# A change to a kernel

A Trainium2 kernel in Tile. Each change is traced through the code before it is run; then its result is given, and at the end why.

## The inputs

From the reference program:

~~~python
D_MODEL = 2048
BATCH = 1
SEQ = 256
DEPTH = 1
HEAD_DIM = 128
N_ATTN_HEADS = 8
ATTN_WIDTH = N_ATTN_HEADS * HEAD_DIM
CONV_CHANNELS = D_MODEL - ATTN_WIDTH
CONV_GROUPS = 8
MIX_WIDTH = ATTN_WIDTH + CONV_CHANNELS
IN_COLS = 3 * ATTN_WIDTH + 2 * CONV_CHANNELS
MOBA_BLOCK = 256
MOBA_TOPK = 3
Q_CHUNK = 64
CONV_WIDTH = 31
D_FF = 4 * D_MODEL
RMS_EPS = 1e-6
LN_EPS = 1e-5
DEPTH_2 = 2
GRID_W = 64
CTX_LEN = 256
HALF_DIM = HEAD_DIM // 2
AXIS_FREQS = HEAD_DIM // 4
ROPE_THETA = 10000.0
N_HEADS_A = 8
N_KV_A = 2
N_HEADS_B = 8
N_KV_B = 2
G_A = N_HEADS_A // N_KV_A
G_B = N_HEADS_B // N_KV_B
Q_BLOCK = 128
WINDOW = 128
BAND = Q_BLOCK + 2 * WINDOW
ATTN_SCALE = HEAD_DIM ** -0.5
NEG_INF = -1e30
Q_W = (N_HEADS_A + N_HEADS_B) * HEAD_DIM
KV_A_W = N_KV_A * HEAD_DIM
KV_B_W = N_KV_B * HEAD_DIM
KV_W = 2 * KV_A_W + 2 * KV_B_W
ATTN_WIDTH_2 = Q_W
EVEN_IN = Q_W + KV_W + ATTN_WIDTH_2
POOL_WIDTH = D_MODEL
POOL_SIZES = (2, 4, 8, 16)
N_POOL_GROUPS = len(POOL_SIZES)
EPS = 1e-6
def setup_inputs(seed=0):
    out = dict(first_inputs(seed))
    for name, value in second_inputs(seed + 1).items():
        if name != "x":
            out[name + "_2"] = value
    return out
def setup_inputs(seed=0):
    import zlib
    import numpy as np
    out = dict(_drawn_inputs(seed))
    spreads = {}
    factors = {'g_mix_pre': 2.945,
     'b_glu': 3.598,
     'ln_conv_g': 3.406,
     'ln_conv_b': 4.214,
     'g_mix_post': 3.649,
     'g_ffn_pre': 4.186,
     'g_ffn_post': 4.714,
     'ev_mod_b_2': 3.235,
     'ev_pre_g_2': 5.105,
     'ev_post_g_2': 22.478,
     'ev_q_norm_2': 8.0,
     'ev_k_norm_2': 8.0,
     'ev_sink_2': 8.0,
     'od_mod_b_2': 4.494,
     'od_pre_g_2': 4.745,
     'od_post_g_2': 23.053,
     'od_pool_scale_2': 3.255}
    for name, (base, spread) in spreads.items():
        noise = np.random.default_rng([zlib.crc32(name.encode()), seed]).standard_normal(out[name].shape)
        drawn = base * np.exp(spread * noise) if base else spread * noise
        out[name] = __import__('jax').numpy.asarray(drawn.astype(out[name].dtype))
    for name, factor in factors.items():
        out[name] = (out[name] * factor).astype(out[name].dtype)
    return out
~~~

## The kernel

This version passes the check below. Parts that the changes do not touch are left out, as marked.

~~~python
import math
from contextlib import ExitStack
import numpy as np
import concourse.bass as bass
import concourse.tile as tile
from concourse import mybir
from concourse._compat import with_exitstack
F32 = mybir.dt.float32
F32R = mybir.dt.float32r
BF16 = mybir.dt.bfloat16
AF = mybir.ActivationFunctionType
OP = mybir.AluOpType
AX = mybir.AxisListType
P = 128
S = 256
KT = 16
DH = 128
SCALE = DH ** -0.5
N_TAPS = 31
PAD = N_TAPS - 1
POOLS = (2, 4, 8, 16)
PCOLS = [
# ... lines 23 to 27 left out
POFF = {}
# ... lines 29 to 32 left out
PTOT = _o
class WUnit:
    def __init__(self, src, pe, post=None, side=None):
        self.src, self.pe, self.post, self.side = src, pe, post, side
class Call:
    def __init__(self, fn, flush=True):
        self.fn, self.flush = fn, flush
@with_exitstack
def tile_net(ctx: ExitStack, tc: tile.TileContext, xT, ctxT, prm, cst, cstb,
# ... lines 42 to 45 left out
    big = ctx.enter_context(tc.tile_pool(name="big", bufs=1))
    wraw = ctx.enter_context(tc.tile_pool(name="wraw", bufs=RAWB))
    wsp = ctx.enter_context(tc.tile_pool(name="wsp", bufs=HLB))
    tp = ctx.enter_context(tc.tile_pool(name="tp", bufs=4))
    sm = ctx.enter_context(tc.tile_pool(name="sm", bufs=2))
    psm = ctx.enter_context(tc.tile_pool(name="psm", bufs=4, space=bass.MemoryType.PSUM))
    pss = ctx.enter_context(tc.tile_pool(name="pss", bufs=2, space=bass.MemoryType.PSUM))
    pst = ctx.enter_context(tc.tile_pool(name="pst", bufs=1, space=bass.MemoryType.PSUM))
    psv = ctx.enter_context(tc.tile_pool(name="psv", bufs=1, space=bass.MemoryType.PSUM))
    drm = ctx.enter_context(tc.tile_pool(name="drm", bufs=1, space=bass.MemoryType.DRAM))
    ctx.enter_context(tc.manual_schedule())
    hT = big.tile([P, KT, S], F32, name="hT")
    G = big.tile([P, KT, S], F32, name="G")
    opA = (big.tile([P, KT, S], F32R, name="Ahi"), big.tile([P, KT, S], F32R, name="Alo"))
    opB = (big.tile([P, KT, S], F32R, name="Bhi"), big.tile([P, KT, S], F32R, name="Blo"))
    prmt = big.tile([P, PTOT], F32, name="prmt")
    cstt = big.tile([P, 128 + 512], F32, name="cstt")
    cstbt = big.tile([P, 128 + 1024], BF16, name="cstbt")
    ones = big.tile([P, P], F32, name="ones")
    eps6 = big.tile([P, 1], F32, name="eps6")
    eps5 = big.tile([P, 1], F32, name="eps5")
    def par(n, i=None, j=None):
        o, e = POFF[n]
        if i is None:
            return prmt[:, o:e]
        return prmt[:, o + i:o + (i + 1 if j is None else j)]
# ... lines 72 to 82 left out
    def bc2(t):
        return t[:, None, :].to_broadcast([P, 2, S])
    def tmp(name="t"):
        return tp.tile([P, 2, S], F32, tag="t", name=name)
    bg = []
    side = []
    st = {"credit": 0.0, "rate": 0.0}
    def pump(amount):
        st["credit"] = min(st["credit"] + amount, 4.0)
        while bg and st["credit"] > 0:
            c, f = bg.pop(0)
            st["credit"] -= c
            f()
    def flush_bg():
        while bg:
            bg.pop(0)[1]()
        st["credit"] = 0.0
    def add_side(gen, delay=0):
        side.append([delay, gen])
    def step_sides():
        for s in list(side):
            if s[0] > 0:
                s[0] -= 1
                continue
            try:
                s[0] = next(s[1]) or 0
            except StopIteration:
                side.remove(s)
    def drain_sides():
        while side:
            step_sides()
# ... lines 114 to 116 left out
    def load_to(n):
        while ptr["load"] <= min(n, len(units) - 1):
            i = ptr["load"]
            raws[i] = wraw.tile([P, 1024], F32, tag="raw", name="raw")
            nc.sync.dma_start(raws[i], units[i].src)
            ptr["load"] += 1
    def split_upto(n):
        while ptr["split"] <= min(n, len(units) - 1):
            i = ptr["split"]
            load_to(i)
            r = raws.pop(i)
            hi = wsp.tile([P, 1024], F32R, tag="hi", name="hi")
            lo = wsp.tile([P, 1024], F32R, tag="lo", name="lo")
            a.activation(hi, r, AF.Copy)
            v.tensor_sub(lo, r, hi)
            splits[i] = (hi, lo)
            ptr["split"] += 1
    def rstd_from(acc, name, n=2048.0):
        ps = pst.tile([P, S], F32, tag="st", name="ps_" + name)
        pe.matmul(ps, ones, acc[:, 0], start=True, stop=False)
        pe.matmul(ps, ones, acc[:, 1], start=False, stop=True)
        sd = sm.tile([P, S], F32, tag="sd", name="sd_" + name, bufs=1)
        a.activation(sd, ps, AF.Sqrt, scale=1.0 / n, bias=eps6)
        r = sm.tile([P, S], F32, tag="rstd", name="r_" + name)
        v.reciprocal(r, sd)
        return r
    def split_to(dst, idx, src):
        a.activation(dst[0][:, idx], src, AF.Copy)
        v.tensor_sub(dst[1][:, idx], src, dst[0][:, idx])
    def mm_half(ps, hi, lo, X, k0, first, last, n=8):
        for j in range(n):
            pe.matmul(ps, hi[:, j], X[0][:, k0 + j], start=first and j == 0, stop=False)
            pe.matmul(ps, hi[:, j], X[1][:, k0 + j], start=False, stop=False)
        for j in range(n):
            pe.matmul(ps, lo[:, j], X[0][:, k0 + j], start=False, stop=last and j == n - 1)
    def kn8(t):
        return t.rearrange("p (k n) -> p k n", k=8)
    def gemm_pairs(W, X, tiles, evac, h0=0, ramp=False):
        items = []
        i0 = 0
        if ramp:
            box = {}
            def part(q, h):
                def f(hi, lo):
                    if h == 0:
                        box[q] = psm.tile([P, 2, S], F32, tag="mm", name="mmr")
                    mm_half(box[q][:, 0], kn8(hi), kn8(lo), X, 8 * h, h == 0, h == 1)
                return f
            def fin(q):
                def f():
                    evac(q // 2, box[q][:, 0:1], q % 2)
                return f
            for h in range(2):
                for q in range(4):
                    items.append(WUnit(W[tiles[q], h0 + h], part(q, h), fin(q) if h else None))
            i0 = 2
        for i in range(i0, len(tiles) // 2):
            box2 = {}
            for q in range(2):
                for h in range(2):
                    def f(hi, lo, q=q, h=h, box2=box2):
                        if q == 0 and h == 0:
                            box2["ps"] = psm.tile([P, 2, S], F32, tag="mm", name="mm")
                        mm_half(box2["ps"][:, q], kn8(hi), kn8(lo), X, 8 * h, h == 0, h == 1)
                    def post(i=i, box2=box2):
                        evac(i, box2["ps"], None)
                    items.append(WUnit(W[tiles[2 * i + q], h0 + h], f,
                                       post if (q == 1 and h == 1) else None))
        return items
    def rng(i, q):
        return slice(2 * i, 2 * i + 2) if q is None else slice(2 * i + q, 2 * i + q + 1)
    items = []
    pools = {}
    def open_pool(name):
        def f():
            cm = tc.tile_pool(name=name, bufs=1)
            pools[name] = (cm, cm.__enter__())
        return Call(f, False)
    def close_pool(name):
        def f():
            pools[name][0].__exit__(None, None, None)
        return Call(f, False)
    def pool(name):
        return pools[name][1]
    z = {}
    def start():
# ... lines 203 to 208 left out
        for n, shp in (("V", [P, 2, 1024]), ("hp", [P, 8, PAD + S]), ("y", [P, 8, S])):
            z[n] = p1.tile(shp, F32, name=n)
        v.memset(z["hp"][:, :, 0:PAD], 0.0)
        z["hbg"] = sm.tile([P, 8], F32, tag="hbg", name="hbg", bufs=1)
# ... lines 213 to 219 left out
        acc = sm.tile([P, 2, S], F32, tag="acc", name="acc_x", bufs=1)
# ... lines 221 to 228 left out
    def x_stats():
        acc = z["acc_x"]
        z["rx"] = rstd_from(acc, "x")
        ps = pst.tile([P, 2], F32, tag="st", name="ps_xt")
        for t in range(2):
            for j in range(2):
                pe.matmul(ps[:, t:t + 1], acc[:, j, t * P:(t + 1) * P], ones[:, 0:1], start=j == 0, stop=j == 1)
        z["rxt"] = sm.tile([P, 2], F32, tag="rxt", name="rxt", bufs=1)
        a.activation(z["rxt"], ps, AF.Sqrt, scale=1.0 / 2048.0, bias=eps6)
        v.reciprocal(z["rxt"], z["rxt"])
    def conv_taps(c0):
        hp, y = z["hp"], z["y"]
        wo = POFF["w_dw"][0]
        def tap(c, j):
            def f():
                w = prmt[:, wo + c * N_TAPS + j:wo + c * N_TAPS + j + 1]
                if j == 0:
                    v.tensor_scalar(y[:, c], hp[:, c, 0:S], w, par("b_dw", c), op0=OP.mult, op1=OP.add)
                else:
                    v.scalar_tensor_tensor(y[:, c], hp[:, c, j:j + S], w, y[:, c], op0=OP.mult, op1=OP.add)
            return f
# ... lines 250 to 252 left out
    def u_evac(i, ps, q):
        t = tmp("ut")
        v.tensor_tensor(t, ps, bc2(z["rx"]), op=OP.mult)
        sg = tmp("us")
        a.activation(sg[:, 0], t[:, 1], AF.Tanh, scale=0.5, bias=z["hbg"][:, i:i + 1])
        a.activation(sg[:, 0], sg[:, 0], AF.Copy, scale=0.5, bias=0.5)
        v.scalar_tensor_tensor(z["hp"][:, i, PAD:], t[:, 0], par("b_glu", i), sg[:, 0], op0=OP.add, op1=OP.mult)
        if i % 2 == 1:
            conv_taps(i - 1)
    def v_units(blk):
        box = {}
        res = []
        for u in range(8):
            def f(hi, lo, u=u):
                if u == 0:
                    box["ps"] = [psm.tile([P, 512], F32, tag="mm", name="mmv") for _ in range(2)]
                h3, l3 = (t.rearrange("p (k n) -> p k n", k=2) for t in (hi, lo))
                for j in range(2):
                    k = 2 * u + j
                    for t in range(2):
                        sl = slice(t * P, (t + 1) * P)
                        ps = box["ps"][t]
                        pe.matmul(ps, opA[0][:, k, sl], h3[:, j], start=k == 0, stop=False)
                        pe.matmul(ps, opA[0][:, k, sl], l3[:, j], start=False, stop=False)
                        pe.matmul(ps, opA[1][:, k, sl], h3[:, j], start=False, stop=k == KT - 1)
            def post():
                for t in range(2):
                    a.activation(z["V"][:, t, blk * 512:(blk + 1) * 512], box["ps"][t], AF.Copy,
                                 scale=z["rxt"][:, t:t + 1])
                if blk == 1:
                    z["v1"] = True
            res.append(WUnit(w_v[blk, u], f, post if u == 7 else None))
        return res
    def attn1(h, q, k, hh):
        slope = 2.0 ** (-(h + 1))
        sc = pss.tile([P, 2, S], F32, tag="sc", name="sc")
# ... lines 289 to 292 left out
        m = sm.tile([P, 4], F32, tag="m", name="m", bufs=4)
# ... lines 294 to 304 left out
        pt = pst.tile([P, 3, P], F32, tag="st", name="pt")
# ... lines 306 to 313 left out
        V = z["V"]
        pv = psv.tile([P, S], F32, tag="pv", name="pv")
# ... lines 316 to 320 left out
    def qk_evac(i, ps, q):
        pr, isk = i // 2, i % 2
        t = pool("p1").tile([P, 2, S], F32, tag="k" if isk else "q", name="qk", bufs=2)
# ... lines 324 to 334 left out
    def ln_conv():
        y = z["y"]
        sq = z["hp"]
        def tree(src, acc):
            v.tensor_add(acc, src[:, 0:2], src[:, 2:4])
            v.tensor_add(acc, acc, src[:, 4:6])
            v.tensor_add(acc, acc, src[:, 6:8])
        def ssum(acc):
            ps = pst.tile([P, S], F32, tag="st", name="ps_ln")
            pe.matmul(ps, ones, acc[:, 0], start=True, stop=False)
            pe.matmul(ps, ones, acc[:, 1], start=False, stop=True)
            return ps
        acc = sm.tile([P, 2, S], F32, tag="acc", name="lna", bufs=1)
# ... lines 348 to 350 left out
        mu = sm.tile([P, S], F32, tag="sd", name="mu", bufs=1)
# ... lines 352 to 355 left out
        acc2 = sm.tile([P, 2, S], F32, tag="acc", name="lnb", bufs=1)
# ... lines 357 to 359 left out
        sd = sm.tile([P, S], F32, tag="sd", name="sdl", bufs=1)
        a.activation(sd, ps, AF.Sqrt, scale=1.0 / 1024.0, bias=eps5)
        r = sm.tile([P, S], F32, tag="rstd", name="rl")
# ... lines 363 to 375 left out
    def out_half_units(h):
        res = []
        for i in range(8):
            box = {}
            for q in range(2):
                def f(hi, lo, q=q, box=box):
                    if q == 0:
                        box["ps"] = psm.tile([P, 2, S], F32, tag="mm", name="mmo")
                    mm_half(box["ps"][:, q], kn8(hi), kn8(lo), opB, 8 * h, True, True)
                def post(i=i, box=box):
                    Gi = G[:, 2 * i:2 * i + 2]
                    if h == 0:
                        a.activation(Gi, box["ps"], AF.Copy)
                    else:
                        v.tensor_add(Gi, Gi, box["ps"])
                        post_sq(i, Gi, Gi, par("g_mix_post"))
                res.append(WUnit(w_out[2 * i + q, h], f, post if q == 1 else None))
        return res
    def post_sq(i, src, dst, g, q=None):
        if i == 0 and not q:
            z["acc"] = sm.tile([P, 2, S], F32, tag="acc", name="acc", bufs=1)
        if q is None:
            if i == 0:
                a.activation(z["acc"], src, AF.Square)
            else:
                t = tmp("sq")
                a.activation(t, src, AF.Square)
                v.tensor_add(z["acc"], z["acc"], t)
            for j in range(2):
                a.activation(dst[:, j], src[:, j], AF.Copy, scale=g[:, 2 * i + j:2 * i + j + 1])
        else:
            if i == 0:
                a.activation(z["acc"][:, q], src[:, 0], AF.Square)
            else:
                t = tmp("sq")
                a.activation(t[:, 0], src[:, 0], AF.Square)
                v.tensor_add(z["acc"][:, q], z["acc"][:, q], t[:, 0])
            a.activation(dst[:, 0], src[:, 0], AF.Copy, scale=g[:, 2 * i + q:2 * i + q + 1])
    def mix_post():
        r = rstd_from(z["acc"], "mix")
        g = par("g_ffn_pre")
        for j in range(8):
            sl = slice(2 * j, 2 * j + 2)
            t = tmp("mt")
            v.tensor_tensor(t, G[:, sl], bc2(r), op=OP.mult)
            v.tensor_add(hT[:, sl], hT[:, sl], t)
            for k in (2 * j, 2 * j + 1):
                a.activation(opA[0][:, k], hT[:, k], AF.Copy, scale=g[:, k:k + 1])
                v.scalar_tensor_tensor(opA[1][:, k], hT[:, k], g[:, k:k + 1], opA[0][:, k],
                                       op0=OP.mult, op1=OP.subtract)
            a.activation(G[:, sl], hT[:, sl], AF.Square)
    def h_stats():
        acc = sm.tile([P, 2, S], F32, tag="acc", name="acc_h", bufs=1)
        v.tensor_add(acc, G[:, 0:2], G[:, 2:4])
        for j in range(2, 8):
            v.tensor_add(acc, acc, G[:, 2 * j:2 * j + 2])
        z["rh"] = rstd_from(acc, "h")
    def rate(x):
        return Call(lambda: st.update(rate=x), False)
    items.append(open_pool("p1"))
    items.append(Call(start, False))
    items.append(rate(1.15))
    u_tiles = [t for i in range(8) for t in (i, 8 + i)]
    uu = gemm_pairs(w_in[16:32], opA, u_tiles, u_evac)
    items += uu[:2] + [Call(x_stats, False)] + uu[2:]
    items += v_units(0)
    qk_tiles = [t for i in range(4) for t in (2 * i, 2 * i + 1, 8 + 2 * i, 9 + 2 * i)]
    items += gemm_pairs(w_in[0:16], opA, qk_tiles, qk_evac)
    items += v_units(1)
    half0 = out_half_units(0)
    def start_ln():
        drain_sides()
        bg.append((1.0, lambda: add_side(ln_conv())))
    items.append(Call(start_ln))
    items += half0
    def end_ln():
        flush_bg()
        drain_sides()
    items.append(Call(end_ln))
    items += out_half_units(1)
    items.append(Call(mix_post))
    items.append(close_pool("p1"))
    mods = {}
    def silu_cols(name, dst):
        t = sm.tile([P, 16], F32, tag="sc16", name="sc16")
        a.activation(t, par(name), AF.Tanh, scale=0.5)
        v.scalar_tensor_tensor(dst, t, 1.0, par(name), op0=OP.add, op1=OP.mult)
        v.tensor_scalar(dst, dst, 0.5, None, op0=OP.mult)
    def mod_jobs(W, grp, who, pname, key, mbn, nbuf):
        hold = {}
        seq = [(b, k) for b in range(2) for k in range(KT)]
        def load(n):
            if n < len(seq):
                b, k = seq[n]
                t = pool(pname).tile([P, 1024], F32, tag="mraw", name="mraw", bufs=nbuf)
                o = grp * 2048 + b * 1024
                nc.gpsimd.dma_start(t, W[k * P:(k + 1) * P, o:o + 1024])
                hold[n] = t
        def unit(n):
            def f():
                b, k = seq[n]
                if n == 0:
                    for w in who:
                        mods[key, w, grp] = big.tile([P, 16], F32, name=f"mc_{key}_{w}_{grp}")
                    for q in range(nbuf):
                        load(q)
                t = hold.pop(n)
                for w in who:
                    if k == 0:
                        hold[w] = pool(pname).tile([P, 1024], F32, tag="macc" + w, name="macc")
                    ac = hold[w]
                    s = z["silu_" + w][:, k:k + 1]
                    if k == 0:
                        v.tensor_scalar(ac, t, s, None, op0=OP.mult)
                    else:
                        v.scalar_tensor_tensor(ac, t, s, ac, op0=OP.mult, op1=OP.add)
                load(n + nbuf)
                if k == KT - 1:
                    for w in who:
                        add_side(fin(w, b, hold[w]), 1)
            return f
        def fin(w, b, ac):
            ps = pst.tile([P, 512], F32, tag="st", name="ps_mod")
            for q in range(2):
                pe.matmul(ps[32 * q:32 * q + 32, :], ones[:, 0:32], ac[:, 512 * q:512 * q + 512],
                          start=True, stop=True)
            row = tp.tile([P, 512], F32, tag="t", name="mrow")
            a.activation(row[0:64], ps[0:64], AF.Copy)
            d = drm.tile([2, 512], F32, name=f"md_{key}_{w}_{grp}_{b}")
            nc.gpsimd.dma_start(d, row[0:64:32, :])
            col = mods[key, w, grp]
            nc.gpsimd.dma_start(col[:, 8 * b:8 * b + 8], d.rearrange("a (b p) -> p (a b)", p=P))
            if b == 1:
                yield 3
                v.tensor_add(col, col, par(mbn, 16 * grp, 16 * grp + 16))
            yield 0
        cost = 1.22 * len(who)
        for n in range(len(seq)):
            bg.append((cost, unit(n)))
    items.append(open_pool("pf"))
    def ffn_start():
        for n, w in (("c", "x"), ("cc", "c")):
            z["silu_" + w] = big.tile([P, 16], F32, name="silu_" + w)
            silu_cols(n, z["silu_" + w])
        mod_jobs(ev_mod, 0, "xc", "pf", "ev", "ev_mb", 3)
        mod_jobs(ev_mod, 1, "xc", "pf", "ev", "ev_mb", 3)
        mod_jobs(ev_mod, 2, "x", "pf", "ev", "ev_mb", 3)
        mod_jobs(od_mod, 0, "x", "pf", "od", "od_mb", 3)
    def ff1_evac(i, ps, q):
        sl = rng(i, q)
        n = 2 if q is None else 1
        y = tmp("fy")
        rb = z["rh"][:, None, :].to_broadcast([P, n, S])
        v.scalar_tensor_tensor(y[:, 0:n], ps, 0.0, rb, op0=OP.max, op1=OP.mult)
        s = tmp("fs")
        a.activation(s[:, 0:n], y[:, 0:n], AF.Square)
        a.activation(opB[0][:, sl], s[:, 0:n], AF.Copy)
        v.tensor_sub(opB[1][:, sl], s[:, 0:n], opB[0][:, sl])
    def ff2_evac(Q):
        def f(i, ps, q):
            Gi = G[:, 2 * i:2 * i + 2]
            if Q == 0:
                a.activation(Gi, ps, AF.Copy)
            else:
                v.tensor_add(Gi, Gi, ps)
                if Q == 3:
                    post_sq(i, Gi, Gi, par("g_ffn_post"))
        return f
    def ctx_prep():
        def ld(j):
            t = pool("pf").tile([P, 2, S], F32, tag="cx", name="cx", bufs=2)
            nc.sync.dma_start(t, ctxT[:, 2 * j:2 * j + 2])
            return t
        def sq(j):
            def f():
                t = ld(j)
                if j == 0:
                    z["acc_c"] = sm.tile([P, 2, S], F32, tag="acc", name="acc_c", bufs=1)
                    a.activation(z["acc_c"], t, AF.Square)
                else:
                    s = tmp("sqc")
                    a.activation(s, t, AF.Square)
                    v.tensor_add(z["acc_c"], z["acc_c"], s)
                if j == 7:
                    add_side(fin(), 2)
            return f
        def fin():
            z["rc"] = rstd_from(z["acc_c"], "c")
            yield 0
        def nrm(j):
            def f():
                t = ld(j)
                if j == 0:
                    drain_sides()
                    z["gsc"] = sm.tile([P, 16], F32, tag="gsc", name="gsc", bufs=1)
                    v.scalar_tensor_tensor(z["gsc"], mods["ev", "c", 1], 1.0, par("ev_pre"), op0=OP.add, op1=OP.mult)
                v.tensor_tensor(t, t, bc2(z["rc"]), op=OP.mult)
                mod_split(opA, j, t, z["gsc"], mods["ev", "c", 0])
            return f
        for j in range(8):
            bg.append((0.6, sq(j)))
        for j in range(4):
            bg.append((2.0, lambda: None))
        for j in range(8):
            bg.append((1.3, nrm(j)))
    def mod_split(dst, j, t, gs, sh):
        f = tmp("ms")
        for q in range(2):
            k = 2 * j + q
            a.activation(f[:, q], t[:, q], AF.Identity, scale=gs[:, k:k + 1], bias=sh[:, k:k + 1])
        split_to(dst, slice(2 * j, 2 * j + 2), f)
    items.append(Call(ffn_start))
    items.append(rate(1.05))
    for Q in range(4):
        f1 = gemm_pairs(w_ff1, opA, list(range(16 * Q, 16 * Q + 16)), ff1_evac, ramp=Q == 0)
        if Q == 0:
            f1 = f1[:4] + [Call(h_stats, False)] + f1[4:]
        items += f1
        f2 = gemm_pairs(w_ff2, opB, list(range(16)), ff2_evac(Q), h0=2 * Q)
        if Q == 3:
            items.append(Call(lambda: ctx_prep()))
        items += f2
    def rope(dst, src, n=2):
        cb = cosT[:, None, :].to_broadcast([P, n, S])
        t1 = tmp("rt1")
        v.tensor_tensor(t1[:, 0:n], src, cb, op=OP.mult)
        t2 = tmp("rt2")
        h = 64
        v.tensor_tensor(t2[0:h, 0:n], src[h:P], sinT[h:P, None, :].to_broadcast([h, n, S]), op=OP.mult)
        v.tensor_tensor(t2[h:P, 0:n], src[0:h], sinT[0:h, None, :].to_broadcast([h, n, S]), op=OP.mult)
        v.tensor_add(dst, t1[:, 0:n], t2[:, 0:n])
    def knorm(dst, ps):
        a.activation(dst, ps, AF.Copy)
        sq = pool("pe").tile([P, 2, S], F32, tag="sq1", name="ksq")
        a.activation(sq, ps, AF.Square)
        yield 0
        p2 = pst.tile([P, 2, S], F32, tag="st", name="ps_k")
        pe.matmul(p2.rearrange("p a b -> p (a b)"), ones, sq.rearrange("p a b -> p (a b)"), start=True, stop=True)
        a.activation(sq, p2, AF.Sqrt, scale=1.0 / DH, bias=eps6)
        v.reciprocal(sq, sq)
        v.scalar_tensor_tensor(dst, dst, par("kn"), sq, op0=OP.mult, op1=OP.mult)
    def kc_evac(i, ps, q):
        K = z["K"]
        if i == 0:
            add_side(knorm(K[:, 0:2, S:2 * S], ps), 0)
        else:
            a.activation(K[:, 2:4, S:2 * S], ps, AF.Copy)
    def kx_evac(i, ps, q):
        K = z["K"]
        if i == 0:
            def g():
                t = pool("pe").tile([P, 2, S], F32, tag="q", name="kn", bufs=2)
                for y in knorm(t, ps):
                    yield y
                rope(K[:, 0:2, 0:S], t)
            add_side(g(), 0)
        else:
            t = tmp("kb")
            a.activation(t, ps, AF.Copy)
            rope(K[:, 2:4, 0:S], t)
    def ffn_post_jobs():
        r = rstd_from(z["acc"], "ffn")
        acc = z["acc_e"] = sm.tile([P, 2, S], F32, tag="acc", name="acc_e", bufs=1)
        for j in range(8):
            resid(j, r, acc)
        z["re"] = rstd_from(acc, "e")
        gs = z["gsx"] = sm.tile([P, 16], F32, tag="gsx", name="gsx", bufs=1)
        v.scalar_tensor_tensor(gs, mods["ev", "x", 1], 1.0, par("ev_pre"), op0=OP.add, op1=OP.mult)
        fx = z["fx"] = sm.tile([P, 16], F32, tag="fx", name="fx", bufs=1)
        v.tensor_mul(fx, mods["ev", "x", 2], par("ev_post"))
    def resid(j, r, acc):
        sl = slice(2 * j, 2 * j + 2)
        t = tmp("rs")
        v.tensor_tensor(t, G[:, sl], bc2(r), op=OP.mult)
        v.tensor_add(hT[:, sl], hT[:, sl], t)
        if j == 0:
            a.activation(acc, hT[:, sl], AF.Square)
        else:
            s = tmp("rq")
            a.activation(s, hT[:, sl], AF.Square)
            v.tensor_add(acc, acc, s)
    def x_operand(j, r, gs, sh):
        sl = slice(2 * j, 2 * j + 2)
        t = tmp("xo")
        v.tensor_tensor(t, hT[:, sl], bc2(r), op=OP.mult)
        mod_split(opB, j, t, gs, sh)
    def ev_start():
        flush_bg()
        drain_sides()
        p2 = pool("pe")
        z["K"] = p2.tile([P, 4, 2 * S], F32, name="K")
        z["V2"] = p2.tile([P, 4, 512], F32, name="V2")
        z["tr"] = z["pv"] = 0
        z["sink8"] = sm.tile([P, 8], F32, tag="sink8", name="sink8", bufs=1)
        v.tensor_scalar(z["sink8"], par("sink"), 1.0 / SCALE, None, op0=OP.mult)
        ffn_post_jobs()
    def ev_operand():
        for j in range(8):
            x_operand(j, z["re"], z["gsx"], mods["ev", "x", 0])
    def v2_units():
        box = {}
        res = []
        for u in range(8):
            def f(hi, lo, u=u):
                if u == 0:
                    box["ps"] = [psm.tile([P, 512], F32, tag="mm", name="mmv") for _ in range(4)]
                h3, l3 = (t.rearrange("p (k n) -> p k n", k=2) for t in (hi, lo))
                for j in range(2):
                    k = 2 * u + j
                    for t in range(4):
                        X = opB if t < 2 else opA
                        sl = slice((t % 2) * P, (t % 2 + 1) * P)
                        ps = box["ps"][t]
                        pe.matmul(ps, X[0][:, k, sl], h3[:, j], start=k == 0, stop=False)
                        pe.matmul(ps, X[0][:, k, sl], l3[:, j], start=False, stop=False)
                        pe.matmul(ps, X[1][:, k, sl], h3[:, j], start=False, stop=k == KT - 1)
            def post():
                for t in range(4):
                    a.activation(z["V2"][:, t], box["ps"][t], AF.Copy)
            res.append(WUnit(ev_v[u], f, post if u == 7 else None))
        return res
    def q_evac(i):
        def f(_, ps, q):
            t = tmp("qr")
            rot = pool("pe").tile([P, 2, S], F32, tag="q", name="q", bufs=2)
            if i < 4:
                sq = pool("pe").tile([P, 2, S], F32, tag="sq1", name="qsq")
                a.activation(sq, ps, AF.Square)
                a.activation(t, ps, AF.Copy, scale=par("qn"))
                add_side(q_stats(i, sq, rot), 0)
            else:
                a.activation(t, ps, AF.Copy)
                for hh in range(2):
                    add_side(attn2(2 * i + hh, rot, hh, None), 1 + 3 * hh)
            rope(rot, t)
        return f
    def q_stats(i, sq, rot):
        ps = psv.tile([P, 4], F32, tag="pv", name="ps_q")
        for hh in range(2):
            for t in range(2):
                pe.matmul(ps[:, 2 * hh + t:2 * hh + t + 1], sq[:, hh, t * P:(t + 1) * P], ones[:, 0:1],
                          start=True, stop=True)
        rq = sm.tile([P, 4], F32, tag="rq", name="rq", bufs=3)
        a.activation(rq, ps, AF.Sqrt, scale=1.0 / DH, bias=eps6)
        v.reciprocal(rq, rq)
        v.tensor_scalar(rq, rq, SCALE, None, op0=OP.mult)
        for hh in range(2):
            add_side(attn2(2 * i + hh, rot, hh, rq[:, 2 * hh:2 * hh + 2]), 3 * hh)
        yield 0
    def z_evac(i):
        def f(_, ps, q):
            th = tmp("zt")
            a.activation(th, ps, AF.Tanh, scale=0.5)
            while z["pv"] < 2 * i - 2:
                step_sides()
            zz = G[:, 12 + 2 * (i % 2):14 + 2 * (i % 2)]
            v.scalar_tensor_tensor(zz, th, 1.0, ps, op0=OP.add, op1=OP.mult)
            z["zz", i] = zz
        return f
    def attn2(h, qt, hh, rq):
        isB = h >= 8
        kv = h // 4
        K, V = z["K"], z["V2"]
        while z["tr"] < h - 1:
            yield 0
        m = sm.tile([P, 6], F32, tag="m2", name="m2", bufs=4)
        scs = []
        for t in range(2):
            sc = pss.tile([P, 2 * S], F32, tag="sc", name="sc2")
            scs.append(sc)
            pe.matmul(sc, qt[:, hh, t * P:(t + 1) * P], K[:, kv], start=True, stop=not isB)
            if isB:
                pe.matmul(sc[:, 0:S], identb, wmask[:, t], start=False, stop=True)
            v.tensor_reduce(m[:, t:t + 1], sc, axis=AX.X, op=OP.max)
        if isB:
            v.tensor_scalar(m[:, 0:2], m[:, 0:2], z["sink8"][:, h - 8:h - 7], -SCALE, op0=OP.max, op1=OP.mult)
# ... lines 752 to 756 left out
        for t in range(2):
            a.activation(p[:, t], scs[t], AF.Exp, scale=SCALE if isB else rq[:, t:t + 1],
                         bias=m[:, t:t + 1], accum_out=m[:, 2 + t:3 + t])
        yield 0
# ... lines 761 to 770 left out
        for t in range(2):
            pt = pst.tile([P, 4, P], F32, tag="st", name="pt2")
# ... lines 773 to 781 left out
        pv = psv.tile([P, S], F32, tag="pv", name="pv2")
        for c in range(4):
            pe.matmul(pv, V[:, c, kv * P:(kv + 1) * P], pT[:, c], start=c == 0, stop=c == 3)
        z["pv"] = h + 1
        y = tmp("y")
        v.tensor_mul(y[:, 0], pv, z["zz", h // 2][:, h % 2])
        split_to(opA, h, y[:, 0])
    def res_evac(gname):
        def f(i, ps, q):
            post_sq(i, ps, G[:, rng(i, q)], z[gname], q)
        return f
    items.append(Call(lambda: (flush_bg(), drain_sides())))
    items.append(close_pool("pf"))
    items.append(open_pool("pe"))
    items.append(Call(ev_start))
    items.append(rate(0.0))
    kc = gemm_pairs(ev_in[16:20], opA, [0, 1, 2, 3], kc_evac)
    items += kc[:4] + [Call(ev_operand, False)] + kc[4:]
    def ev_mods():
        mod_jobs(od_mod, 1, "x", "pe", "od", "od_mb", 2)
        mod_jobs(od_mod, 2, "x", "pe", "od", "od_mb", 2)
    items.append(Call(ev_mods))
    items.append(rate(0.75))
    items += gemm_pairs(ev_in[16:20], opB, [0, 1, 2, 3], kx_evac)
    items += v2_units()
    def qz(kind, i):
        base = 2 * i + (0 if kind == "q" else 20)
        return gemm_pairs(ev_in, opB, [base, base + 1], (q_evac if kind == "q" else z_evac)(i))
    items += qz("q", 0)
    for i in range(8):
        if i < 7:
            items += qz("q", i + 1)
        items += qz("z", i)
    evo = gemm_pairs(ev_out, opA, list(range(16)), res_evac("fx"), ramp=True)
    items += evo[:4] + [Call(drain_sides)] + evo[4:]
    def od_start():
        flush_bg()
        drain_sides()
        r = rstd_from(z["acc"], "evo")
        acc = sm.tile([P, 2, S], F32, tag="acc", name="acc_o", bufs=1)
        for j in range(8):
            resid(j, r, acc)
        ro = rstd_from(acc, "o")
        gs = sm.tile([P, 16], F32, tag="gsx", name="gso", bufs=1)
        v.scalar_tensor_tensor(gs, mods["od", "x", 1], 1.0, par("od_pre"), op0=OP.add, op1=OP.mult)
        for j in range(8):
            x_operand(j, ro, gs, mods["od", "x", 0])
        fx = z["fo"] = sm.tile([P, 16], F32, tag="fx", name="fo", bufs=1)
        v.tensor_mul(fx, mods["od", "x", 2], par("od_post"))
        z["hps"] = sm.tile([P, 16], F32, tag="hps", name="hps", bufs=1)
        v.tensor_scalar(z["hps"], par("pool_scale"), 0.5, None, op0=OP.mult)
    W_U = 8 + S + 8
    def od_bufs():
        p3 = pool("po")
        z["up"] = [p3.tile([P, 4, W_U], F32, name=f"up{i}") for i in range(1)]
        z["s1"] = [p3.tile([P, 4, W_U], F32, name=f"s1{i}") for i in range(2)]
        for t in z["up"]:
            v.memset(t[:, :, 0:8], 0.0)
            v.memset(t[:, :, 8 + S:], 0.0)
        z["cnt"] = p3.tile([P, 4, S], F32, name="cnt")
        nc.gpsimd.dma_start(z["cnt"], cnt)
    def u3_evac(g):
        def f(i, ps, q):
            up = z["up"][0]
            n0 = 2 * i if q is None else 2 * i + q
            n = 2 if q is None else 1
            a.activation(up[:, n0:n0 + n, 8:8 + S], ps, AF.Copy)
            if (q is None and i == 1) or (i == 1 and q == 1):
                windows(g)
        return f
    def windows(g):
        up = z["up"][0]
        w = POOLS[g]
        A, B = z["s1"]
        L = 8 + S + 8
        v.tensor_add(A[:, :, 1:L], up[:, :, 0:L - 1], up[:, :, 1:L])
        cur, other = A, B
        lo, hi, sz = 1, L, 2
        while sz < w:
            d = sz // 2
            v.tensor_add(other[:, :, lo + d:hi - d], cur[:, :, lo:hi - 2 * d], cur[:, :, lo + 2 * d:hi])
            lo, hi = lo + d, hi - d
            cur, other = other, cur
            sz *= 2
        cb = z["cnt"][:, g:g + 1].to_broadcast([P, 4, S])
        v.tensor_tensor(other[:, :, 8:8 + S], cur[:, :, 8:8 + S], cb, op=OP.mult)
        v.tensor_sub(cur[:, :, 8:8 + S], other[:, :, 8:8 + S], up[:, :, 8:8 + S])
        ph = pool("po").tile([P, 4, S], F32R, tag="ph", name="ph")
        pl = pool("po").tile([P, 4, S], F32R, tag="pl", name="pl")
        a.activation(ph, cur[:, :, 8:8 + S], AF.Copy)
        v.tensor_sub(pl, cur[:, :, 8:8 + S], ph)
        z["pool"] = (ph, pl)
    def g3_evac(g):
        def f(i, ps, q):
            th = tmp("gt")
            a.activation(th, ps, AF.Tanh, scale=0.5)
            zz = pool("po").tile([P, 2, S], F32, tag="gz", name="gz", bufs=2)
            v.scalar_tensor_tensor(zz, th, 1.0, ps, op0=OP.add, op1=OP.mult)
            z["gz", g, i] = zz
        return f
    def pool_units(g):
        res = []
        for i in range(2):
            box = {}
            def f(hi, lo, box=box):
                h4, l4 = (t.rearrange("p (n k m) -> p n k m", n=2, k=4) for t in (hi, lo))
                ps = box["ps"] = psm.tile([P, 2, S], F32, tag="mm", name="mmp")
                for q in range(2):
                    mm_half(ps[:, q], h4[:, q], l4[:, q], z["pool"], 0, True, True, n=4)
            def post(i=i, box=box):
                ps = box["ps"]
                y = tmp("py")
                for q in range(2):
                    n = 4 * g + 2 * i + q
                    v.scalar_tensor_tensor(y[:, q], ps[:, q], z["hps"][:, n:n + 1], z["gz", g, i][:, q],
                                           op0=OP.mult, op1=OP.mult)
                split_to(opA, slice(4 * g + 2 * i, 4 * g + 2 * i + 2), y)
            res.append(WUnit(od_pool[g, i], f, post))
        return res
    items.append(Call(od_start))
    items.append(close_pool("pe"))
    items.append(open_pool("po"))
    items.append(Call(od_bufs))
    for g in range(4):
        items += gemm_pairs(od_in, opB, list(range(4 * g, 4 * g + 4)), u3_evac(g), ramp=g == 0)
        items += gemm_pairs(od_in, opB, list(range(16 + 4 * g, 20 + 4 * g)), g3_evac(g))
        items += pool_units(g)
    items += gemm_pairs(od_out, opA, list(range(16)), res_evac("fo"), ramp=True)
    def final():
        r = rstd_from(z["acc"], "fin")
        for j in range(8):
            sl = slice(2 * j, 2 * j + 2)
            t = tmp("fo")
            v.tensor_tensor(t, G[:, sl], bc2(r), op=OP.mult)
            v.tensor_add(hT[:, sl], hT[:, sl], t)
            nc.sync.dma_start(out[:, sl], hT[:, sl])
    items.append(Call(final))
    items.append(close_pool("po"))
    units.extend(it for it in items if isinstance(it, WUnit))
    deferred = []
    def run_deferred():
        while deferred:
            deferred.pop(0)()
    n = 0
    for it in items:
        if isinstance(it, Call):
            if it.flush:
                run_deferred()
# ... lines 930 to 938 left out
        step_sides()
        pump(st["rate"])
        n += 1
    run_deferred()
def _feat(t):
    return np.ascontiguousarray(t.reshape(S, KT, P).transpose(2, 1, 0))
def _stat(w, k=8):
    K, N = w.shape
    return np.ascontiguousarray(
        w.reshape(K // (k * P), k, P, N // P, P).transpose(3, 0, 2, 1, 4)).reshape(N // P, K // (k * P), P, k * P)
def _mov(w):
    K, N = w.shape
    return np.ascontiguousarray(
        w.reshape(8, 2, P, N // 512, 512).transpose(3, 0, 2, 1, 4)).reshape(N // 512, 8, P, 1024)
def _cols(t):
    return t.reshape(-1, P).T
def _constants():
    import ml_dtypes
    pos = np.arange(S)
    inv = np.float32(10000.0) ** (-np.arange(32, dtype=np.float32) / np.float32(32))
    ang = np.concatenate([(pos // 64).astype(np.float32)[:, None] * inv,
                          (pos % 64).astype(np.float32)[:, None] * inv], axis=-1).astype(np.float32)
    cos, sin = np.cos(ang).T, np.sin(ang).T
    cst = np.concatenate([np.eye(P), np.concatenate([cos, cos]), np.concatenate([sin, -sin])], axis=1)
    q = np.arange(S).reshape(2, P)[:, :, None]
    k = np.arange(S)[None, None, :]
    nd = np.where(k <= q, -(q - k), -1e30).transpose(1, 0, 2).reshape(P, 2 * S)
    wm = np.where(np.abs(k - q) <= 128, 0.0, -1e30).transpose(1, 0, 2).reshape(P, 2 * S)
    cstb = np.concatenate([np.eye(P), nd, wm], axis=1)
    t = np.arange(S)
    cnt = np.stack([1.0 / (np.clip(t + w // 2, 0, S) - np.clip(t - w // 2, 0, S)) for w in POOLS])
    cnt = np.broadcast_to(cnt.astype(np.float32)[None], (P, 4, S))
    return (np.ascontiguousarray(cst.astype(np.float32)), np.ascontiguousarray(cstb.astype(ml_dtypes.bfloat16)),
            np.ascontiguousarray(cnt))
def kernel(**inputs):
    import concourse.bacc as _bacc
    from concourse.bass_utils import run_bass_kernel_spmd as _run
    w = {k: np.asarray(t) for k, t in inputs.items()}
    f = {
        "g_mix_pre": _cols(w["g_mix_pre"]), "b_glu": _cols(w["b_glu"]), "b_dw": _cols(w["b_dw"]),
        "ln_g": _cols(w["ln_conv_g"]), "ln_b": _cols(w["ln_conv_b"]), "g_mix_post": _cols(w["g_mix_post"]),
        "g_ffn_pre": _cols(w["g_ffn_pre"]), "g_ffn_post": _cols(w["g_ffn_post"]),
        "ev_pre": _cols(w["ev_pre_g_2"]), "ev_post": _cols(w["ev_post_g_2"]),
        "ev_mb": _cols(w["ev_mod_b_2"]), "od_mb": _cols(w["od_mod_b_2"]),
        "od_pre": _cols(w["od_pre_g_2"]), "od_post": _cols(w["od_post_g_2"]),
        "pool_scale": _cols(w["od_pool_scale_2"]), "c": _cols(w["c_2"]), "cc": _cols(w["c_ctx_2"]),
        "qn": _cols(w["ev_q_norm_2"]), "kn": _cols(w["ev_k_norm_2"]),
        "sink": np.broadcast_to(w["ev_sink_2"].reshape(1, 8), (P, 8)),
        "w_dw": w["w_dw"].reshape(N_TAPS, 8, P).transpose(2, 1, 0).reshape(P, 8 * N_TAPS),
    }
    prm = np.ascontiguousarray(np.concatenate([f[n] for n, _ in PCOLS], axis=1))
    cst, cstb, cnt = _constants()
    wi = w["w_in"][0]
    ei = w["ev_w_in_2"][0]
    ekq = np.concatenate([ei[:, 0:2304], ei[:, 2560:2816], ei[:, 3072:]], axis=1)
    ev = np.concatenate([ei[:, 2304:2560], ei[:, 2816:3072]], axis=1)
    pw = w["od_pool_w_2"][0]
    pw = np.ascontiguousarray(pw.reshape(4, 4, P, 2, 2, P).transpose(0, 3, 2, 4, 1, 5)).reshape(4, 2, P, 1024)
    arrays = {
        "xT": _feat(w["x"][0]), "ctxT": _feat(w["ctx_2"][0]), "prm": prm, "cst": cst, "cstb": cstb,
        "w_in": _stat(np.concatenate([wi[:, 0:2048], wi[:, 3072:]], axis=1)), "w_v": _mov(wi[:, 2048:3072]),
        "w_out": _stat(w["w_out"][0]), "w_ff1": _stat(w["w_ff1"][0]), "w_ff2": _stat(w["w_ff2"][0]),
        "ev_mod": np.ascontiguousarray(w["ev_mod_w_2"][0]), "ev_in": _stat(ekq), "ev_v": _mov(ev)[0],
        "ev_out": _stat(w["ev_w_out_2"][0]), "od_mod": np.ascontiguousarray(w["od_mod_w_2"][0]),
        "od_in": _stat(w["od_w_in_2"][0]), "od_pool": pw, "od_out": _stat(w["od_w_out_2"][0]), "cnt": cnt,
    }
    nc = _bacc.Bacc("TRN2", target_bir_lowering=False, num_devices=1)
    args = [nc.dram_tensor(f"in_{n}", t.shape, mybir.dt.from_np(t.dtype), kind="ExternalInput").ap()
            for n, t in arrays.items()]
    args.append(nc.dram_tensor("out_y", (P, KT, S), F32, kind="ExternalOutput").ap())
    with tile.TileContext(nc) as tc:
        tile_net(tc, *args)
    r = _run(nc, [{f"in_{n}": t for n, t in arrays.items()}], core_ids=[0])
    y = np.asarray(r.results[0]["out_y"])
    return np.ascontiguousarray(y.transpose(2, 1, 0)).reshape(1, S, KT * P)
~~~

## The check

Each version is built for the chip and then run in the instruction-level simulator with its race detector on. The run must end, and the outputs must be finite and agree with the reference within bounds. A version can fail by a data race, a semaphore race, a deadlock, NaN or inf, wrong values, a read of memory that it has not written, or a refusal by the build. The simulator fills memory that was never written with NaN and refuses most reads of bytes that still belong to an earlier tile. Tile gives a tile its slot at its first write; tiles of one tag take their slots in the order in which the code first writes them, while other ready work may be reordered; a deadlock over slots is found when the kernel is built.

## Change 1, to the kernel above

~~~diff
--- before.py
+++ after.py
@@ -462,7 +462,7 @@
         v.scalar_tensor_tensor(dst, t, 1.0, par(name), op0=OP.add, op1=OP.mult)
         v.tensor_scalar(dst, dst, 0.5, None, op0=OP.mult)
     def mod_jobs(W, grp, who, pname, key, mbn, nbuf):
-        hold = {}
+        hold, jobs = {}, []
         seq = [(b, k) for b in range(2) for k in range(KT)]
         def load(n):
             if n < len(seq):
@@ -482,7 +482,7 @@
                 t = hold.pop(n)
                 for w in who:
                     if k == 0:
-                        hold[w] = pool(pname).tile([P, 1024], F32, tag="macc" + w, name="macc")
+                        hold[w] = pool(pname).tile([P, 1024], F32, tag="macc" + w, name="macc", bufs=2 if pname == "pf" else 1)
                     ac = hold[w]
                     s = z["silu_" + w][:, k:k + 1]
                     if k == 0:
@@ -492,7 +492,7 @@
                 load(n + nbuf)
                 if k == KT - 1:
                     for w in who:
-                        add_side(fin(w, b, hold[w]), 1)
+                        add_side(fin(w, b, hold[w]), 6)
             return f
         def fin(w, b, ac):
             ps = pst.tile([P, 512], F32, tag="st", name="ps_mod")
@@ -511,16 +511,15 @@
             yield 0
         cost = 1.22 * len(who)
         for n in range(len(seq)):
-            bg.append((cost, unit(n)))
+            jobs.append((cost, unit(n)))
+        return jobs
     items.append(open_pool("pf"))
     def ffn_start():
         for n, w in (("c", "x"), ("cc", "c")):
             z["silu_" + w] = big.tile([P, 16], F32, name="silu_" + w)
             silu_cols(n, z["silu_" + w])
-        mod_jobs(ev_mod, 0, "xc", "pf", "ev", "ev_mb", 3)
-        mod_jobs(ev_mod, 1, "xc", "pf", "ev", "ev_mb", 3)
-        mod_jobs(ev_mod, 2, "x", "pf", "ev", "ev_mb", 3)
-        mod_jobs(od_mod, 0, "x", "pf", "od", "od_mb", 3)
+        for g, w in ((0, "xc"), (1, "xc"), (2, "x")):
+            bg.extend(mod_jobs(ev_mod, g, w, "pf", "ev", "ev_mb", 3))
     def ff1_evac(i, ps, q):
         sl = rng(i, q)
         n = 2 if q is None else 1
@@ -533,13 +532,13 @@
         v.tensor_sub(opB[1][:, sl], s[:, 0:n], opB[0][:, sl])
     def ff2_evac(Q):
         def f(i, ps, q):
-            Gi = G[:, 2 * i:2 * i + 2]
+            Gi = G[:, rng(i, q)]
             if Q == 0:
                 a.activation(Gi, ps, AF.Copy)
             else:
                 v.tensor_add(Gi, Gi, ps)
                 if Q == 3:
-                    post_sq(i, Gi, Gi, par("g_ffn_post"))
+                    post_sq(i, Gi, Gi, par("g_ffn_post"), q)
         return f
     def ctx_prep():
         def ld(j):
@@ -550,7 +549,7 @@
             def f():
                 t = ld(j)
                 if j == 0:
-                    z["acc_c"] = sm.tile([P, 2, S], F32, tag="acc", name="acc_c", bufs=1)
+                    z["acc_c"] = pool("pf").tile([P, 2, S], F32, tag="acc_c", name="acc_c")
                     a.activation(z["acc_c"], t, AF.Square)
                 else:
                     s = tmp("sqc")
@@ -585,13 +584,13 @@
             a.activation(f[:, q], t[:, q], AF.Identity, scale=gs[:, k:k + 1], bias=sh[:, k:k + 1])
         split_to(dst, slice(2 * j, 2 * j + 2), f)
     items.append(Call(ffn_start))
-    items.append(rate(1.05))
+    items.append(rate(0.85))
     for Q in range(4):
         f1 = gemm_pairs(w_ff1, opA, list(range(16 * Q, 16 * Q + 16)), ff1_evac, ramp=Q == 0)
         if Q == 0:
             f1 = f1[:4] + [Call(h_stats, False)] + f1[4:]
         items += f1
-        f2 = gemm_pairs(w_ff2, opB, list(range(16)), ff2_evac(Q), h0=2 * Q)
+        f2 = gemm_pairs(w_ff2, opB, list(range(16)), ff2_evac(Q), h0=2 * Q, ramp=True)
         if Q == 3:
             items.append(Call(lambda: ctx_prep()))
         items += f2
@@ -798,10 +797,10 @@
     kc = gemm_pairs(ev_in[16:20], opA, [0, 1, 2, 3], kc_evac)
     items += kc[:4] + [Call(ev_operand, False)] + kc[4:]
     def ev_mods():
-        mod_jobs(od_mod, 1, "x", "pe", "od", "od_mb", 2)
-        mod_jobs(od_mod, 2, "x", "pe", "od", "od_mb", 2)
+        for g in range(2):
+            bg.extend(mod_jobs(od_mod, g, "x", "pe", "od", "od_mb", 2))
     items.append(Call(ev_mods))
-    items.append(rate(0.75))
+    items.append(rate(0.8))
     items += gemm_pairs(ev_in[16:20], opB, [0, 1, 2, 3], kx_evac)
     items += v2_units()
     def qz(kind, i):
@@ -826,8 +825,6 @@
         v.scalar_tensor_tensor(gs, mods["od", "x", 1], 1.0, par("od_pre"), op0=OP.add, op1=OP.mult)
         for j in range(8):
             x_operand(j, ro, gs, mods["od", "x", 0])
-        fx = z["fo"] = sm.tile([P, 16], F32, tag="fx", name="fo", bufs=1)
-        v.tensor_mul(fx, mods["od", "x", 2], par("od_post"))
         z["hps"] = sm.tile([P, 16], F32, tag="hps", name="hps", bufs=1)
         v.tensor_scalar(z["hps"], par("pool_scale"), 0.5, None, op0=OP.mult)
     W_U = 8 + S + 8
@@ -838,8 +835,9 @@
         for t in z["up"]:
             v.memset(t[:, :, 0:8], 0.0)
             v.memset(t[:, :, 8 + S:], 0.0)
-        z["cnt"] = p3.tile([P, 4, S], F32, name="cnt")
+        z["cnt"] = p3.tile([P, 4, 16], F32, name="cnt")
         nc.gpsimd.dma_start(z["cnt"], cnt)
+        bg.extend(mod_jobs(od_mod, 2, "x", "po", "od", "od_mb", 2))
     def u3_evac(g):
         def f(i, ps, q):
             up = z["up"][0]
@@ -863,9 +861,13 @@
             lo, hi = lo + d, hi - d
             cur, other = other, cur
             sz *= 2
-        cb = z["cnt"][:, g:g + 1].to_broadcast([P, 4, S])
-        v.tensor_tensor(other[:, :, 8:8 + S], cur[:, :, 8:8 + S], cb, op=OP.mult)
-        v.tensor_sub(cur[:, :, 8:8 + S], other[:, :, 8:8 + S], up[:, :, 8:8 + S])
+        v.scalar_tensor_tensor(other[:, :, 8:8 + S], cur[:, :, 8:8 + S], 1.0 / w, up[:, :, 8:8 + S],
+                               op0=OP.mult, op1=OP.subtract)
+        for e, c0 in ((0, 8), (1, S)):
+            cb = z["cnt"][:, g:g + 1, 8 * e:8 * e + 8].to_broadcast([P, 4, 8])
+            v.tensor_tensor(other[:, :, c0:c0 + 8], cur[:, :, c0:c0 + 8], cb, op=OP.mult)
+            v.tensor_sub(other[:, :, c0:c0 + 8], other[:, :, c0:c0 + 8], up[:, :, c0:c0 + 8])
+        cur = other
         ph = pool("po").tile([P, 4, S], F32R, tag="ph", name="ph")
         pl = pool("po").tile([P, 4, S], F32R, tag="pl", name="pl")
         a.activation(ph, cur[:, :, 8:8 + S], AF.Copy)
@@ -902,11 +904,18 @@
     items.append(close_pool("pe"))
     items.append(open_pool("po"))
     items.append(Call(od_bufs))
+    items.append(rate(0.7))
     for g in range(4):
         items += gemm_pairs(od_in, opB, list(range(4 * g, 4 * g + 4)), u3_evac(g), ramp=g == 0)
         items += gemm_pairs(od_in, opB, list(range(16 + 4 * g, 20 + 4 * g)), g3_evac(g))
         items += pool_units(g)
-    items += gemm_pairs(od_out, opA, list(range(16)), res_evac("fo"), ramp=True)
+    def od_gate():
+        flush_bg()
+        drain_sides()
+        fx = z["fo"] = sm.tile([P, 16], F32, tag="fx", name="fo", bufs=1)
+        v.tensor_mul(fx, mods["od", "x", 2], par("od_post"))
+    oo = gemm_pairs(od_out, opA, list(range(16)), res_evac("fo"), ramp=True)
+    items += oo[:2] + [Call(od_gate, False)] + oo[2:]
     def final():
         r = rstd_from(z["acc"], "fin")
         for j in range(8):
@@ -967,7 +976,8 @@
     cstb = np.concatenate([np.eye(P), nd, wm], axis=1)
     t = np.arange(S)
     cnt = np.stack([1.0 / (np.clip(t + w // 2, 0, S) - np.clip(t - w // 2, 0, S)) for w in POOLS])
-    cnt = np.broadcast_to(cnt.astype(np.float32)[None], (P, 4, S))
+    cnt = np.concatenate([cnt[:, :8], cnt[:, -8:]], axis=1)
+    cnt = np.broadcast_to(cnt.astype(np.float32)[None], (P, 4, 16))
     return (np.ascontiguousarray(cst.astype(np.float32)), np.ascontiguousarray(cstb.astype(ml_dtypes.bfloat16)),
             np.ascontiguousarray(cnt))
 def kernel(**inputs):
~~~

### Trace

1. Hunks in order.
   - `mod_jobs`: returns a `jobs` list instead of filling `bg`. Tag `macc`+w gets `bufs=2` in pool `pf` and 1 in `pe` and `po`. The delay of side `fin` goes from 1 to 6.
   - `ffn_start`: three groups; od group 0 leaves `pf`.
   - `ff2_evac`: slices by `rng(i, q)` and passes q to `post_sq`; ff2 gets `ramp=True`.
   - `acc_c`: moves from `sm` tag `acc` to `pf`.
   - Rates: 0.85, 0.8, and a new 0.7.
   - `ev_mods`: od groups 0 and 1 in `pe`. Group 2 moves to `po`.
   - `fo`: moves from `od_start` to `od_gate`.
   - `cnt`: 16 columns; `windows` uses 1/w inside and counts at the edges.

2. ff2 ramp. Does `post_sq` serve q=0,1? For i=0, q=0, `i == 0 and not q` allocates `acc` and squares into `[:, 0]`. q=1 skips the allocation and fills `[:, 1]`. i=1 adds to each half. From i=2 q is None, and full pairs are used. Src and dst are [P,1,S], ps is `box[q][:, 0:1]`, and gain column 2i+q is right. Closed by `rng`.

3. `acc_c` in `pf`. Its last reader is `fin` through `rstd_from`. `nrm(0)` calls `drain_sides`, and a flush and drain precede `close_pool("pf")`. The private slot no longer competes with `acc`. Closed.

4. Windows. With w=16 the count is full for 8 ≤ t ≤ 248. The edges are t 0..7 (columns 8..15) and t 248..255 (columns 256..263 = S..S+7). `cnt[:, :8]` and `cnt[:, -8:]` match them. For w=2, `other` is B, and columns 8..263 are all written before any edge read; the edge product overwrites from `cur`, then subtracts `up`. The smaller windows take the count at the edges too. The DRAM shape is (P,4,16) on both sides. Values close.

5. Gate. `fo` is first read by the first od_out evacuation, after `oo[4]`. `od_gate` runs after `oo[1]` with flush and drain, so `mods["od","x",2]` is complete. Group 2 costs 32 × 1.22 = 39.04; the po loop has 4 × (8+8+2) = 72 units × 0.7 = 50.4 credit, so it normally finishes earlier. od groups 0 and 1 are flushed by `od_start` before their read and before `pe` closes. Closed.

6. `macc` in `pf`, two slots. After the last job of b=0 at step T, the side counts 6..0 over T+1..T+6 and runs at T+7. The next half writes the other slot, and 16 jobs at 1.22/0.85 take about 23 steps, longer than 7. Single-who groups therefore never need a third slot; two-who groups are slower still. Closed.

7. `macc` in `pe`, one slot. Does the second half's first write come before the first half's last read?
   - Credit is 0 at `ev_mods` (`flush_bg`, then rate 0). Steps are counted from the first kx unit.
   - Job m runs at the first step t with 0.8t > 1.22m.
   - m=15 (b=0, k=15): 18.3, so t=23. m=16 (b=1, k=0): 19.52, so t=25.
   - `add_side(fin(...), 6)` enters at pump 23, counts down in steps 24..29 and runs at 30. No extra `step_sides` comes from `z_evac(0)`, as its bound is -2.
   - At t=25 `v.tensor_scalar(ac, t, s, ...)` is thus the first write of a new `macc` whose only slot is held by the old tile. The old tile's readers are the `pe.matmul(... ac[...])` pair in `fin`, emitted at step 30.
   
   So a VectorE instruction waits for a TensorE instruction that is five steps later in the code.

8. Does that only stall? The passing code can also place the write first. With rate 1.05 and credit 4, `pf` group 2 has m=15 at t=164 and m=16 at t=165, while its `fin` with delay 1 runs at 166. There only one unit lies between, and its weights were presumably split ahead (the driver lines are left out). That gap needs nothing from VectorE after the blocked write, so it does not by itself settle the gap of five.

9. What must TensorE do between steps 25 and 30? Units: kx 1-8, v2 9-16, q0 17-20, q1 21-24, z0 25-28, q2 29-32.
   - Each unit's matmuls read `lo` from `v.tensor_sub(lo, r, hi)`. How far `split_upto` runs ahead is left out (HLB and the driver loop), so this link is strong but not counted exactly.
   - The attention sides need no such guess. `q_evac(1)` adds `q_stats(1)` about step 24, which starts `attn2(2)` about step 26, within a step depending on the left-out driver.
   - `attn2(2)` emits `v.tensor_reduce(m[:, t:t + 1], sc, ...)` after the blocked write on VectorE. The `Exp` takes `bias=m[:, t:t + 1]`, so ScalarE waits for it.
   - Later come the `pt2` tiles and `pe.matmul(pv, V..., pT[:, c], ...)`, which need that Exp. The pv matmuls are emitted near steps 27-29, ahead of step 30 on TensorE; parts of this body are left out, but the pv matmul is printed.

10. Is the ring closed? VectorE is stopped at the b=1, k=0 write, waiting for the slot. The slot waits for `fin`'s matmuls. TensorE reaches those only after attention matmuls waiting on the Exp, which waits on the reduce behind the blocked VectorE write. The Trainium skill states that VectorE and ScalarE queues are strict FIFO and that TensorE matmuls stay in program order. `tc.manual_schedule()` together with the credit pump points to the written order being kept per engine. If the builder moved the reduce or `fin` forward, the ring would open; that is the remaining doubt.

11. Other places. The same shape recurs in `pe` at b=1 to the next group, and in `po` at b=0 to b=1: 1.22/0.7 is under two steps per job against a delay of 6, with `windows` and `lo` splits on VectorE between. PSUM tags are unchanged in count. The DRAM tile names stay distinct, `md_od_x_0..2`.

12. Weighing. Arithmetic, indices and lifetimes outside `macc` close. The one-slot `macc` with its reader put off by six steps in `pe` makes a cycle through VectorE, ScalarE and TensorE, met first in the even layer while scheduling slots. The forecast is a slot deadlock found at the build; a pass would need reordering across the blocked VectorE write.

Verdict before the run: it deadlocks (chance of passing: 27 in 100).

### Result

The version deadlocked.

~~~text
DeadlockException: Deadlock detected!
Tile mraw_14028 (needed by I-14029, InstDMACopy from kernel.py::472) is waiting for a slot of tag 'mraw' (without tag= or offset=, a tile's tag is its name) of pool 'pe' (bufs=2); all of that tag's slots are held by mraw_13890, mraw_13927.
Tile raw_14150 (needed by I-14151, InstDMACopy from kernel.py::121) is waiting for a slot of tag 'raw' (without tag= or offset=, a tile's tag is its name) of pool 'wraw' (bufs=5); all of that tag's slots are held by raw_13929, raw_13959, raw_14030, raw_14083, raw_14117.
Tile macc_14026 (needed by I-14027, InstTensorScalarPtr from kernel.py::489) is waiting for a slot of tag 'maccx' of pool 'pe' (bufs=1); all of that tag's slots are held by macc_13152.
If the tiles on a line above must be live at the same time, raise bufs= for their tag or give some of them another tag.
  line 1019, in kernel: with tile.TileContext(nc) as tc:
~~~

## Trying a fix

Steps 7 to 10 found this fault: `macc_14026`, in `maccx` of `pe` (bufs=1), waits for `macc_13152`, whose reader `fin` comes too late. The `mraw` and `raw` waits likely follow it. `po` has the same slip. The delay must suit one slot; a second slot needs unproved space.

~~~diff
--- before.py
+++ after.py
@@ -493,5 +493,5 @@
                 if k == KT - 1:
                     for w in who:
-                        add_side(fin(w, b, hold[w]), 6)
+                        add_side(fin(w, b, hold[w]), 6 if pname == "pf" else 0)
             return f
         def fin(w, b, ac):
~~~

With delay 0, `fin` runs in the next `step_sides()`, ahead of the next `pump`. Rates 0.8 and 0.7 stay below 1.22, so one pump cannot run both k=15 and the following k=0. A delay of 1 would still let m=32 (step 49) precede `fin` (step 50). No space is added. The remaining risks are an earlier TensorE wait and a fault hidden in `po`. Chance of passing: 85 in 100.

The patched version passed the check.

The pass confirms that an earlier `fin` clears the deadlock; the patched version was not run on a chip. The patch cures the fault for the check, by placing the readers ahead of the next accumulator's first write. It gives up the change's later `fin` in `pe` and `po`, even the one step of delay before it, and keeps it in `pf`. No run tested `po` alone.

## Why change 1 failed

The message names the one slot of `maccx` and the tile that holds it; that the holder's last readers are the matmuls of `fin` comes from the code. The passing kernel also had one slot, but with delay 1 and rate 0.75 `fin` comes at step 27, ahead of job 16 in that step's `pump`. The patched version restores that order: `fin` comes at step 24, ahead of job 16 at step 25.

On a chip. The build stops while the instructions are being ordered, so no program exists and nothing reaches a chip.

The trace in hindsight. The forecast was right, for the right cause. Step 7 decided it: 23, 25 and 30 recount correctly. One claim of step 9 is false: the `pv` matmuls of `attn2(2)` cannot come near steps 27-29, because with no yield between, the lines after them read `z["zz", h // 2]`, and `z_evac(1)` sets `z["zz", 1]` only after the z units at steps 33-36, later than `fin` at 30.

Step 9 guessed at how far `split_upto` runs ahead; the message's full `raw` slots make that route likely. The attention route of steps 9 and 10 is not named and stays unproved: without the `pv` matmuls it rests on the `pt2` lines, which are left out in part, so step 9's "need no such guess" does not hold.

Step 11's "`windows` and `lo` splits on VectorE between" is weak on `windows`: in `po` jobs 15 and 16 fall at steps 27 and 28 and `fin` at 34, while the u3 units of g = 1 end at 26, so that call likely precedes the write; the deferral lines are left out. In the patched version `fin` comes there at step 28, ahead of job 16 in that step's `pump`.

Step 10's doubt about reordering is settled: the build did not move `fin` ahead of the blocked write.

To carry over. When a change delays the last reader of a tile, or brings forward the next tiles of its tag, count in the written order whether the first write that needs its slot again comes before that reader; with one slot that is the next tile's, with n slots the n-th next tile's if the tiles between still hold the other slots. If it does, check whether work needed to reach the reader queues behind that write.
